# A change to a kernel

A Trainium2 kernel in Tile for eight cores. Each change is traced through the code before it is run; then its result is given, and at the end why.

## The inputs

From the reference program:

~~~python
D_MODEL = 1024
BATCH = 1
SEQ = 512
DEPTH = 2
HEAD_DIM = 64
MIX_WIDTH = D_MODEL
N_HEADS_TOTAL = MIX_WIDTH // HEAD_DIM
N_HEADS_DIFF = N_HEADS_TOTAL // 4
N_HEADS_DIL = (N_HEADS_TOTAL - N_HEADS_DIFF) // 2
N_HEADS_NA = N_HEADS_TOTAL - N_HEADS_DIFF - N_HEADS_DIL
DIFF_QK_DIM = HEAD_DIM // 2
DIL_PATTERNS = ((128, 1), (512, 4), (2048, 16))
GRID_W = 64
NA_KH = 8
NA_KW = 16
D_FF = 2816
CONV_W = 3
ROPE_THETA = 10000.0
Q_BLOCK = 128
EPS = 1e-6
NEG = -1e30
kernel_name = "hybrid_diff_dilated_neighborhood_encoder"
_drawn_inputs = setup_float32
def setup_float32(seed: int = 0) -> dict:
    key = jax.random.key(0)
    ks = jax.random.split(key, 16)
    D = D_MODEL
    def nrm(k, shape, s):
        return jax.random.normal(k, shape, jnp.float32) * s
    return {
        "x": nrm(ks[0], (BATCH, SEQ, D), 1.0),
        "c": nrm(ks[1], (BATCH, D), 1.0),
        "w_ada": nrm(ks[2], (DEPTH, D, 6 * D), 0.5 * D ** -0.5),
        "b_ada": nrm(ks[3], (DEPTH, 6 * D), 0.02),
        "g_attn": 1.0 + nrm(ks[4], (DEPTH, D), 0.02),
        "w_in": nrm(ks[5], (DEPTH, D, 3 * MIX_WIDTH), D ** -0.5),
        "diff_lambda": nrm(ks[6], (DEPTH, 4, DIFF_QK_DIM), 0.1),
        "diff_subln": 1.0 + nrm(ks[7], (DEPTH, HEAD_DIM), 0.02),
        "na_rpb": nrm(ks[8], (DEPTH, N_HEADS_NA, 2 * NA_KH - 1, 2 * NA_KW - 1), 0.1),
        "w_out": nrm(ks[9], (DEPTH, MIX_WIDTH, D), MIX_WIDTH ** -0.5),
        "g_ffn": 1.0 + nrm(ks[10], (DEPTH, D), 0.02),
        "w_up": nrm(ks[11], (DEPTH, D, 2 * D_FF), D ** -0.5),
        "conv_w": nrm(ks[12], (DEPTH, CONV_W, D_FF), CONV_W ** -0.5),
        "conv_b": nrm(ks[13], (DEPTH, D_FF), 0.02),
        "w_down": nrm(ks[14], (DEPTH, D_FF, D), D_FF ** -0.5),
        "g_final": 1.0 + nrm(ks[15], (D,), 0.02),
    }
def setup_float32(seed=0):
    import zlib
    import numpy as np
    out = dict(_drawn_inputs(seed))
    spreads = {}
    factors = {'g_attn': 8.0,
     'diff_lambda': 8.0,
     'diff_subln': 8.0,
     'na_rpb': 8.0,
     'g_ffn': 6.884,
     'conv_b': 8.0,
     'g_final': 2.849}
    for name, (base, spread) in spreads.items():
        noise = np.random.default_rng([zlib.crc32(name.encode()), seed]).standard_normal(out[name].shape)
        drawn = base * np.exp(spread * noise) if base else spread * noise
        out[name] = __import__('jax').numpy.asarray(drawn.astype(out[name].dtype))
    for name, factor in factors.items():
        out[name] = (out[name] * factor).astype(out[name].dtype)
    return out
def setup_inputs():
    return {k: jnp.asarray(v).astype(jnp.bfloat16) for k, v in setup_float32(0).items()}
~~~

## The kernel

This version passes the check below. Parts that the changes do not touch are left out, as marked.

~~~python
import math
import numpy as np
import concourse.bass as bass
from concourse import mybir
BF = mybir.dt.bfloat16
F16 = mybir.dt.float16
F32 = mybir.dt.float32
ALU = mybir.AluOpType
ACT = mybir.ActivationFunctionType
AX = mybir.AxisListType
NEG = -1e30
GROUPS = [list(range(8))]
EPS = 1e-6
FL = 1088
P_B = ((0, 256), (256, 512))
P_D = ((0, 240), (240, 384), (384, 512))
F_CUTS = (((0, 120), (120, 240)), ((240, 312), (312, 384)), ((384, 512),))
WARM = {"x": 5}
def input_shard_spec():
    ax = ("core_a", "core_b", "hbm")
    return {
        "w_out": (None, None, ax),
        "w_down": (None, ax, None),
        "conv_w": (None, None, ax),
        "conv_b": (None, ax),
        "g_attn": (None, ax),
        "g_ffn": (None, ax),
        "g_final": (ax,),
    }
def _bf(a):
    import ml_dtypes
    return np.ascontiguousarray(a).astype(ml_dtypes.bfloat16)
# ... lines 33 to 77 left out
def kernel(tc, ins, outs):
# ... lines 79 to 91 left out
    with contextlib.ExitStack() as st:
# ... lines 93 to 96 left out
        scr = [nc.dram_tensor(f"toep{l}", (2, 8, FL), BF, kind="Internal") for l in range(2)]
        def T(shape, dt, name, tag=None):
            return wp.tile(shape, dt, name=name, tag=tag or name)
        def W(shape, dt, tag, bufs=None):
            return wk.tile(shape, dt, tag=tag, name=tag, bufs=bufs)
        def mm(tag="mm"):
            return ps.tile([128, 512], F32, tag=tag, name=tag)
        def after(late, early):
            tc.add_manual_dep(late.ins, early.ins.name, mybir.DependencyInfo(mybir.DependencyClass.Sync, mybir.DependencyReason.DATA), reason="keep the DMA queues short for an exchange")
        st.enter_context(tc.manual_schedule(engines={mybir.EngineType.PE, mybir.EngineType.Activation, mybir.EngineType.DVE, mybir.EngineType.SP}))
        wada = [[None] * 6 for l in range(2)]
        def load_ada(l, i, q=sp):
            src = ins["w_ada"][l].rearrange("(p j) (s e f) -> p j s e f", j=8, s=6, e=8)
            wada[l][i] = wp.tile([128, 8, 128], BF, name=f"wada{l}{i}", tag="wada", bufs=10)
            q.dma_start(out=wada[l][i][:], in_=src[:, :, i, bass.ds(pid, 1), :].rearrange("p j e f -> p j (e f)"))
# ... lines 112 to 114 left out
        def load_x(t, q):
            q.dma_start(out=x_n[t][:], in_=ins["x"][0, t * 128:(t + 1) * 128, :])
# ... lines 117 to 129 left out
        dlam = T([128, 2, 128], BF, "dlam")
        pool.dma_start(out=dlam[:], in_=ins["diff_lambda"].rearrange("l a b -> l (a b)").rearrange("(o l) f -> o l f", o=1).to_broadcast([128, 2, 128]))
        subl = T([128, 2, 64], BF, "subl")
        pool.dma_start(out=subl[:], in_=ins["diff_subln"].rearrange("(o l) f -> o l f", o=1).to_broadcast([128, 2, 64]))
        pool.dma_start(out=vec[14:16], in_=ins["g_ffn"][:, :])
        pool.dma_start(out=vec[16:17], in_=ins["g_final"].rearrange("(a f) -> a f", a=1))
        cvec = T([8, 352], BF, "cvec")
        pool.dma_start(out=cvec[0:6], in_=ins["conv_w"].rearrange("l j f -> (l j) f"))
        pool.dma_start(out=cvec[6:8], in_=ins["conv_b"][:, :])
        CHS = ((0, 128), (128, 128), (256, 96))
        win = [T([128, 8, 384], BF, f"win{l}") for l in range(2)]
        def load_win(l, which=(2, 3, 0, 1, 4, 5), gate=None):
            src = ins["w_in"][l].rearrange("(r p) f -> p r f", p=128)
            qa, qb = 64 * pid, 64 * pid + 768 * hiB
            offs = (qa + 1792 * hiA, 768 + qb, 256 + qa + 1920 * hiA, 1152 + qb, 512 + qa + 2048 * hiA, 1536 + qb)
            for i in which:
                o = nc.s_assert_within(offs[i], 0, 3008, skip_runtime_bounds_check_because="pid is in range(8), so every head offset lies in w_in")
                d = sp.dma_start(out=win[l][:, :, 64 * i:64 * i + 64], in_=src[:, :, bass.ds(o, 64)])
                if gate is not None:
                    after(d, gate)
                    gate = None
# ... lines 151 to 156 left out
        def scr_toep(l):
            s = scr[l]
            for dst, h0, n in ((s[1, 6:8], 0, 2), (s[0, 4:8], 2, 4)):
                sp.dma_start(
                    out=dst[:, 49:49 + 15 * 64].rearrange("h (a b) -> h a b", a=15)[:, :, 0:31],
                    in_=ins["na_rpb"][l, h0:h0 + n])
        def load_toep(l):
            for sl in range(2):
                row = scr[l][sl, bass.ds(pid, 1), :]
                sp.dma_start(out=toep[l][:, sl], in_=bass.AP(row.tensor, row.offset + 1, [[1, 128], [1, 896]]))
# ... lines 167 to 206 left out
        wide = T([128, 512], F16, "wide")
        pool.memset(wide[:], 1.0)
        def warm(n):
            if n:
                w = mm()
                for i in range(n):
                    pe.matmul(w[:], lhsT=ones_h[:], rhs=wide[:], start=True, stop=True)
# ... lines 214 to 219 left out
        csf = T([128, 8], F32, "csf")
        dve.scalar_tensor_tensor(csf[:], th[:], 1.0, cf[:], ALU.add, ALU.mult)
        dve.tensor_copy(cs[:, 0], csf[:])
        dve.tensor_tensor(cs[:, 1], csf[:], cs[:, 0], ALU.subtract)
# ... lines 224 to 227 left out
        def vec_cols():
            p = pt.tile([128, 4, 128], BF, tag="tp", name="tpv")
            pe.transpose(p[:, 0, 0:14], vec[0:14], idb[0:14, 0:14])
            dve.tensor_copy(vc[:, 0:14], p[:, 0, 0:14])
        xT = T([128, 8, 512], BF, "xT")
        ms0, rcol0, rms0 = T([128, 4], F32, "ms0"), T([128, 4], F32, "rcol0"), T([128, 4], F32, "rms0")
        def x_sq(t):
            xsq = W([128, 1024], BF, "t1")
            act.activation(xsq[:], x_n[t][:], ACT.Square, accum_out=ms0[:, t:t + 1])
        def x_tr(t):
            p = pt.tile([128, 8, 128], BF, tag="tp", name="tpx")
            for r in range(8):
                pe.transpose(p[:, r], x_n[t][:, 128 * r:128 * r + 128], idb[:])
            if t == 3:
                act.activation(xT[:, 0:4, 128 * t:128 * t + 128], p[:, 0:4], ACT.Copy)
                dve.tensor_copy(xT[:, 4:8, 128 * t:128 * t + 128], p[:, 4:8])
            else:
                dve.tensor_copy(xT[:, :, 128 * t:128 * t + 128], p[:])
        mod = [T([128, 6], F32, f"mod{l}") for l in range(2)]
        gsc = [T([128, 2], F32, f"gsc{l}") for l in range(2)]
        def ada(l, c0, c1, before=None, a=None):
            a = mm() if a is None else a
            if before:
                before()
            n = c1 - c0
            for i in range(c1 - 1, c0 - 1, -1):
                for j in range(8):
                    pe.matmul(a[:, 2 * (i - c0):2 * (i - c0) + 2], lhsT=wada[l][i][:, j], rhs=cs[:, :, j], start=j == 0, stop=j == 7)
            return a
        def ada_post(l, c0, c1, a):
            n = c1 - c0
            s2 = W([128, 6], F32, "ada2", 2)
            av = a[:, 0:2 * n].rearrange("p (n t) -> p n t", t=2)
            dve.tensor_tensor(s2[:, 0:n], av[:, :, 0], vc[:, 6 * l + c0:6 * l + c1], ALU.add)
            dve.tensor_tensor(mod[l][:, c0:c1], av[:, :, 1], s2[:, 0:n], ALU.add)
            for i in (1, 4):
                if c0 <= i < c1:
                    k = 0 if i == 1 else 1
                    dve.scalar_tensor_tensor(gsc[l][:, k:k + 1], mod[l][:, i:i + 1], 1.0, vc[:, 12 + 2 * k + l:13 + 2 * k + l], ALU.add, ALU.mult)
        def gather(dst, src, pat, stream):
            with tc.collective(replica_groups=GROUPS, shared_outs=[d[:] for d in dst], sems=len(dst), stream=stream) as cc:
                for d, s, p_, sem in zip(dst, src, pat, cc.sems):
                    n = cc.remote_dma_broadcast_einops(d[:], s[:], remote_sem=sem, repeat=p_)
                    cc.wait_inc(sem, n, acquire=[d[:]])
        AG = "R p f -> S p R f"
# ... lines 273 to 275 left out
        m0, m0g = T([128, 2], F32, "m0"), T([128, 8, 2], F32, "m0g")
        dve.tensor_copy(m0[:, 0:1], gsc[0][:, 0:1])
        m0i = dve.tensor_copy(m0[:, 1:2], mod[0][:, 0:1])
        gather([m0g], [m0], [AG], "s0")
        load_later(m0i)
# ... lines 281 to 289 left out
        rot16 = T([128, 128], F16, "rot16")
        warm(WARM["x"])
        dve.tensor_scalar(ms0[:], ms0[:], 1.0 / 1024, EPS, ALU.mult, ALU.add)
        pool.tensor_tensor(rcol0[:], ms0[:], mhalf[:, 0:4], ALU.pow)
        def x_norms2(rp0):
            dve.tensor_tensor(rms0[:], ms0[:], rcol0[:], ALU.mult)
            for t in range(4):
                dg_ = W([128, 128], F32, "dg32", 4)
                dve.tensor_scalar(dg_[:], ident[:], rcol0[:, t:t + 1], None, ALU.mult)
                pe.matmul(rp0[:, 128 * t:128 * t + 128], lhsT=ones_f[:], rhs=dg_[:], start=True, stop=True)
                dve.tensor_scalar(drms0[:, t], id16[:], rms0[:, t:t + 1], None, ALU.mult)
            dve.tensor_copy(rot16[:], rotT)
        def x_norms3(rp0):
            act.activation(rstd0[:], rp0[:], ACT.Copy)
            pool.tensor_tensor(cosr[:], cosT, rstd0[:], ALU.mult)
            pool.tensor_tensor(sinr[:], sinT, rstd0[:], ALU.mult)
        lamn, gv = T([128, 2], F32, "lamn"), T([128, 2, 64], F32, "gv")
        isd = mskT[:, 3:4]
        mexp = T([128, 1], F32, "mexp")
        cwc = T([128, 3, 8], F32, "cwc")
        pool.memset(cwc[:], 0.0)
        wsum = T([128, 2, 3], F32, "wsum")
        cdd = [T([128, 9, 128], F16, f"cd{l}") for l in range(2)]
        def conv_diag(l):
            for k in range(3):
                for j in range(3):
                    pool.tensor_scalar(cdd[l][:, 3 * k + j, :], id16[:], cwc[:, k, 3 * l + j:3 * l + j + 1], None, ALU.mult)
        X = T([128, 512], F32, "X")
        def small_consts():
            p = pt.tile([128, 4, 128], BF, tag="tp", name="tpv2")
# ... lines 320 to 326 left out
            for l in range(2):
                dve.tensor_reduce(wsum[:, l], cwc[:, :, 3 * l:3 * l + 3], AX.X, ALU.add)
            for l in range(2):
                lam_init = 0.8 - 0.6 * math.exp(-0.3 * l)
                pr = W([128, 2, 32], F32, "lpr")
                pool.tensor_tensor(pr[:, 0], dlam[:, l, 0:32], dlam[:, l, 32:64], ALU.mult)
                pool.tensor_tensor(pr[:, 1], dlam[:, l, 64:96], dlam[:, l, 96:128], ALU.mult)
                sm = W([128, 2], F32, "lsm")
                dve.tensor_reduce(sm[:], pr[:], AX.X, ALU.add)
                ex = W([128, 2], F32, "lex")
                act.activation(ex[:], sm[:], ACT.Exp)
                df = W([128, 1], F32, "ldf")
                dve.scalar_tensor_tensor(df[:], ex[:, 1:2], -lam_init, ex[:, 0:1], ALU.add, ALU.subtract)
                dve.tensor_tensor(lamn[:, l:l + 1], df[:], isd, ALU.mult)
                g1 = W([128, 64], F32, "lg1")
                pool.tensor_scalar(g1[:], subl[:, l], 1.0 - lam_init, -1.0, ALU.mult, ALU.add)
                pool.tensor_scalar(gv[:, l], g1[:], isd, 1.0, ALU.mult, ALU.add)
        def x_own():
            p = pt.tile([128, 4, 128], BF, tag="tp", name="tpo")
            for t in range(4):
                pe.transpose(p[:, t], xo[:, t], idb[:])
            act.activation(X[:], p[:].rearrange("p a b -> p (a b)"), ACT.Copy)
        shf, shg = T([128, 8, 1], F16, "shf"), T([128, 8, 2], F16, "shg")
        def send_shifts(l):
            if l == 0:
                shs = T([128, 1], F16, "shs0")
                dve.tensor_copy(shs[:], mod[0][:, 3:4])
                gather([shf], [shs], [AG], "s0")
            else:
                shs = T([128, 2], F16, "shs1")
                dve.tensor_copy(shs[:], mod[1][:, 0:4:3])
                gather([shg], [shs], [AG], "s0")
        def ffn_bias(l):
            bgu = T([128, 2, 3], F32, f"bgu{l}")
            cb = T([128, 3], F32, f"cb{l}")
            g = T([128, 3, 514], F16, f"g{l}", "g")
            pool.memset(bgu[:], 0.0)
            b = mm()
            for s in range(2):
                for k, (o, n) in enumerate(CHS):
                    for r in range(8):
                        pe.matmul(b[0:n, 3 * s + k:3 * s + k + 1], lhsT=wup[l][:, r, s, o:o + n], rhs=(shg[:, r, 1:2] if l else shf[:, r]), start=r == 0, stop=r == 7)
                yield
            bv_ = b[:, 0:6].rearrange("p (s k) -> p s k", s=2)
# ... lines 371 to 374 left out
            dve.tensor_tensor(cb[:], wsum[:, l], bgu[:, 0], ALU.mult)
            dve.tensor_tensor(cb[:], cb[:], cwc[:, :, 6 + l], ALU.add)
            yield bgu, cb, cdd[l], g
        def qkv_bias(l, sh):
            b = mm()
            for r in range(8):
                pe.matmul(b[:, 0:384], lhsT=sh(r).to_broadcast([128, 128]), rhs=win[l][:, r], start=r == 0, stop=r == 7)
            o = T([128, 384], F16, f"bqkv{l}", "bqkv")
            act.activation(o[:], b[:, 0:384], ACT.Copy)
            return o
        def rope0_mul(q):
            t1, t2 = W([128, 512], F32, "t1"), W([128, 512], F32, "t2")
            dve.tensor_tensor(t1[:], q[:], cosr[:], ALU.mult)
            dve.tensor_tensor(t2[:], q[:], sinr[:], ALU.mult)
            return t1, t2
        def rope0_mm(tt, dst, s0, s1):
            pe.matmul(dst[:, s0:s1], lhsT=ident[:], rhs=tt[0][:, s0:s1], start=True, stop=False)
            pe.matmul(dst[:, s0:s1], lhsT=rotT, rhs=tt[1][:, s0:s1], start=False, stop=True)
        def vt(l, vq, rb, s0, s1):
            dve.tensor_tensor(vT[:, s0:s1], vq[:, s0:s1], rb, ALU.mult)
        def v_tiles(v):
            tp = pt.tile([128, 4, 128], F16, tag="tp", name="tpvt")
            for k in range(4):
                pe.transpose(tp[:, k], vT[:, 128 * k:128 * k + 128], id16[:])
            act.activation(v[:], tp[:], ACT.Copy)
        class Attn:
            def __init__(self, l, kst, qs, v, oT, bv=None):
                self.bv = bv
                self.l, self.kst, self.qs, self.v, self.oT = l, kst, qs, v, oT
                self.s, self.e, self.nm, self.sm, self.rc, self.x = {}, {}, {}, {}, {}, {}
            def S(self, t, u):
                sl = slice(128 * t, 128 * t + 128)
                bo = 384 - 128 * t
                s = self.s[t, u] = mm()
                slot = 0 if u < 2 else 1
                if u != 1:
                    pe.matmul(s[:], lhsT=anti[:], rhs=toep[self.l][:, slot, bo:bo + 512], start=True, stop=False)
                pe.matmul(s[:], lhsT=self.qs[u][:, sl], rhs=self.kst[slot][:], start=u == 1, stop=True)
            def M(self, t, u):
                if u == 0:
                    self.nm[t] = W([128, 3], F32, "nm", 4)
                    self.sm[t] = W([128, 3], F32, "sm", 4)
                dve.tensor_reduce(self.nm[t][:, u:u + 1], self.s[t, u][:], AX.X, ALU.max, negate=True)
            def E(self, t, u):
                e = self.e[t, u] = W([128, 512], F16, "e", 7)
                act.activation(e[:], self.s[t, u][:], ACT.Exp, bias=self.nm[t][:, u:u + 1], accum_out=self.sm[t][:, u:u + 1])
            def prep(self, t):
                rc = self.rc[t] = W([128, 3], F32, "rc", 4)
                dve.reciprocal(rc[:], self.sm[t][:])
                d0, d1 = W([128, 128], F16, "d0", 3), W([128, 128], F16, "d1", 3)
                dve.tensor_scalar(d0[:], id16[:], rc[:, 0:1], None, ALU.mult)
                dve.tensor_scalar(d1[:], id16[:], rc[:, 1:2], lamn[:, self.l:self.l + 1], ALU.mult, ALU.mult)
                self.x[t, "d"] = d0, d1
            def TB(self, t):
                tb = self.x[t, "tb"] = pt.tile([128, 4, 128], F16, tag="tp", name="tpb")
                for k in range(4):
                    pe.transpose(tb[:, k], self.e[t, 2][:, 128 * k:128 * k + 128], id16[:])
            def TA(self, t):
                ta = self.x[t, "ta"] = pt.tile([128, 4, 128], F32, tag="tp", name="tpa")
                d0, d1 = self.x[t, "d"]
                for k in range(4):
                    ks = slice(128 * k, 128 * k + 128)
                    pe.matmul(ta[:, k], lhsT=self.e[t, 0][:, ks], rhs=d0[:], start=True, stop=False)
                    pe.matmul(ta[:, k], lhsT=self.e[t, 1][:, ks], rhs=d1[:], start=False, stop=True)
            def pB(self, t):
                p = self.x[t, "pB"] = W([128, 4, 128], F16, "pT", 4)
                dve.tensor_copy(p[:], self.x[t, "tb"][:])
            def pA(self, t):
                p = self.x[t, "pA"] = W([128, 4, 128], F16, "pT", 4)
                act.activation(p[:], self.x[t, "ta"][:], ACT.Copy)
            def PV(self, t):
                o = self.x[t, "o"] = mm()
                for s, pT in ((1, self.x[t, "pB"]), (0, self.x[t, "pA"])):
                    for k in range(4):
                        pe.matmul(o[:, 64 * s:64 * s + 64], lhsT=pT[:, k], rhs=self.v[:, k, 64 * s:64 * s + 64], start=k == 0, stop=k == 3 and not (self.bv and s == 0))
                if self.bv:
                    pe.matmul(o[:, 0:64], lhsT=id16[:], rhs=self.bv[0][:], start=False, stop=True)
            def c1a(self, t):
                o = self.x[t, "o"]
                o16 = self.x[t, "o16"] = W([128, 128], F16, "o16", 3)
                sq = W([128, 64], F32, "osq", 2)
                ss = self.x[t, "ss"] = W([128, 1], F32, "oss", 3)
                act.activation(sq[:], o[:, 0:64], ACT.Square, accum_out=ss[:])
            def c1b(self, t):
                o, o16 = self.x[t, "o"], self.x[t, "o16"]
                f1 = self.x[t, "f1"] = W([128, 1], F32, "f1", 3)
                dve.tensor_scalar(f1[:], self.x[t, "ss"][:], 1.0 / 64, EPS, ALU.mult, ALU.add)
                pool.tensor_tensor(f1[:], f1[:], mexp[:], ALU.pow)
                if self.bv:
                    dve.scalar_tensor_tensor(o16[:, 64:128], o[:, 64:128], self.rc[t][:, 2:3], self.bv[1], ALU.mult, ALU.add)
                else:
                    dve.tensor_scalar(o16[:, 64:128], o[:, 64:128], self.rc[t][:, 2:3], None, ALU.mult)
            def c2a(self, t):
                o, o16 = self.x[t, "o"], self.x[t, "o16"]
                dve.scalar_tensor_tensor(o16[:, 0:64], o[:, 0:64], self.x[t, "f1"][:], gv[:, self.l], ALU.mult, ALU.mult)
            def c2b(self, t):
                tp = self.x[t, "tp"] = self.x[t, "o"][:, 256:320].bitcast(F16)
                pe.transpose(tp, self.x[t, "o16"][:], id16[:])
            def c2c(self, t):
                act.activation(self.oT[t // 2][:, 128 * (t % 2):128 * (t % 2) + 128], self.x[t, "tp"], ACT.Copy)
            def it(self, t, mid=None, scores=True, hook=None):
                if t < 3:
                    self.S(t + 1, 0)
                if scores:
                    self.M(t, 0)
                    self.E(t, 0)
                if t >= 2:
                    self.c1b(t - 2)
                if t >= 1:
                    self.prep(t - 1)
                    self.TB(t - 1)
                if t >= 2:
                    self.c2a(t - 2)
                    self.c2b(t - 2)
                if t >= 1:
                    self.TA(t - 1)
                if scores:
                    self.M(t, 1)
                if t >= 2:
                    self.c2c(t - 2)
                if mid:
                    mid()
                if scores:
                    self.E(t, 1)
                if hook:
                    hook()
                if t < 3:
                    self.S(t + 1, 1)
                if t >= 1:
                    self.pA(t - 1)
                    self.pB(t - 1)
                if scores:
                    self.M(t, 2)
                if t >= 1:
                    self.PV(t - 1)
                if scores:
                    self.E(t, 2)
                if t >= 1:
                    self.c1a(t - 1)
                if t < 3:
                    self.S(t + 1, 2)
        def norm_send(l, kind, s0, s1, stream):
            n = s1 - s0
            nt = (n + 127) // 128
            nm = f"{l}{kind}{s0}"
            gi = 0 if kind == "a" else 1
            y = T([128, n], F16, "y" + nm, f"y{kind}{s0}")
            dve.tensor_scalar(y[:], X[:, s0:s1], gsc[l][:, gi:gi + 1], None, ALU.mult)
            yg, sg = T([128, 8, n], F16, "yg" + nm, f"yg{s0}" if kind == "f" else {0: "wl", 240: "dg0", 384: "x_n2"}[s0]), T([128, 8, nt], F32, "sg" + nm, f"sg{kind}{s0}")
            gather([yg], [y], [AG], stream)
            sq = W([128, 272], BF, "xsq1")
            act.activation(sq[:, 0:n], X[:, s0:s1], ACT.Square)
            def stats():
                q = mm()
                s_ = T([128, nt], F32, "ss" + nm, f"ss{kind}{s0}")
                nf = n // 128
                if n % 128:
                    pool.memset(s_[:], 1.0)
                for j in range(nt):
                    m = min(128, n - 128 * j)
                    pe.matmul(q[0:m, j:j + 1], lhsT=sq[:, 128 * j:128 * j + m], rhs=ones_b[:, 0:1], start=True, stop=True)
                dve.tensor_scalar(s_[:, 0:nf], q[:, 0:nf], EPS / 8, None, ALU.add)
                if n % 128:
                    dve.tensor_scalar(s_[0:n % 128, nf:nt], q[0:n % 128, nf:nt], EPS / 8, None, ALU.add)
                gather([sg], [s_], [AG], stream + "s")
            return yg, sg, stats
        def norm_red(sg, n):
            nt = (n + 127) // 128
            ms, rc = W([128, 4], F32, "msr", 3), W([128, 4], F32, "rcs", 3)
            dve.tensor_reduce(ms[:, 0:nt], sg[:].rearrange("p r t -> p t r"), AX.X, ALU.add)
            pool.tensor_tensor(rc[:, 0:nt], ms[:, 0:nt], mhalf[:, 0:nt], ALU.pow)
            return ms, rc, nt
        def norm_diag(mr):
            ms, rc, nt = mr
            dg_ = W([128, 2, 128], F16, "dg16", 3)
            for j in range(nt):
                dve.tensor_scalar(dg_[:, j], id16[:], rc[:, j:j + 1], None, ALU.mult)
            return dg_
        def norm_diag_act(mr):
            ms, rc, nt = mr
            dg_ = W([128, 2, 128], F16, "dg16", 3)
            for j in range(nt):
                act.activation(dg_[:, j], id16[:], ACT.Copy, scale=rc[:, j:j + 1])
            return dg_
        def rope_bias():
            p = mm()
            for i in range(2):
                pe.matmul(p[:, i:i + 1], lhsT=bb1[:, 128 * i:128 * i + 128], rhs=id16[:, 0:1], start=True, stop=True)
            bc = T([128, 2], F16, "bc")
            dve.tensor_copy(bc[:], p[:, 0:2])
            yield
            p2 = mm()
            pe.matmul(p2[:, 0:2], lhsT=rot16[:], rhs=bc[:], start=True, stop=True)
            bc2 = T([128, 4], F32, "bc2")
            dve.tensor_copy(bc2[:, 0:2], p[:, 0:2])
            dve.tensor_copy(bc2[:, 2:4], p2[:, 0:2])
            o = T([128, 2, 512], F16, "ropb", "sinr")
            yield
            for i in range(2):
                t_ = W([128, 512], F16, "t1")
                dve.tensor_scalar(t_[:], sinT, bc2[:, 2 + i:3 + i], None, ALU.mult)
                dve.scalar_tensor_tensor(o[:, i], cosT, bc2[:, i:i + 1], t_[:], ALU.mult, ALU.add)
                yield
            b2 = T([128, 64], F16, "bvA")
            dve.scalar_tensor_tensor(b2[:], bb1[:, 256:320], lamn[:, 1:2], bb1[:, 256:320], ALU.mult, ALU.add)
            yield o, b2
        def norm_rows(dg_, n):
            b = mm()
            for j in range(0, n, 128):
                m = min(128, n - j)
                pe.matmul(b[:, j:j + m], lhsT=ones_h[:], rhs=dg_[:, j // 128, 0:m], start=True, stop=True)
            rb = W([128, 272], F32, "rb", 2)
            act.activation(rb[:, 0:n], b[:, 0:n], ACT.Copy)
            return rb
        def finish_send(i, s0, s1, cuts, stream):
            n = s1 - s0
            nt = len(cuts)
            m = cuts[0][1] - cuts[0][0]
            xq = W([128, 272], BF, "xsq1")
            act.activation(xq[:, 0:n], xfin[:, s0:s1], ACT.Square)
            q, q2 = mm(), mm()
            fs32 = T([128, nt, 65], F32, f"fs{i}")
            fs = fs32[:].bitcast(F16)
            for k, (a, b) in enumerate(cuts):
                pe.matmul(q[0:m, 128 * k:128 * k + 128], lhsT=xfin[:, a:b], rhs=gdiag[:], start=True, stop=True)
            for k, (a, b) in enumerate(cuts):
                pe.matmul(q2[0:m, k:k + 1], lhsT=xq[:, a - s0:b - s0], rhs=ones_b[:, 0:1], start=True, stop=True)
            dve.tensor_copy(fs[0:m, :, 0:128], q[0:m, 0:128 * nt].rearrange("p (t f) -> p t f", t=nt))
            dve.tensor_scalar(fs32[0:m, :, 64], q2[0:m, 0:nt], EPS / 8, None, ALU.add)
            fg32 = T([128, 8, nt * 65], F32, f"fg{i}", ("yg0", "yg256", "x_n3")[i])
            mx = m
            gather([fg32[0:mx]], [fs32[0:mx].rearrange("p a b -> p (a b)")], [AG], stream)
            return fg32, nt, cuts, mx
        otn = iter(range(5))
        def finish_recv(st_):
            fg32, nt, cuts, mx = st_
            fv = fg32[:].rearrange("p r (t f) -> p r t f", t=nt)
            fh = fg32[:].bitcast(F16).rearrange("p r (t f) -> p r t f", t=nt)
            rf, ssf = W([128, 3], F32, "rf", 2), W([128, 3], F32, "ssf", 2)
            dve.tensor_reduce(ssf[0:mx, 0:nt], fv[0:mx, :, :, 64].rearrange("p r t -> p t r"), AX.X, ALU.add)
            pool.tensor_tensor(rf[0:mx, 0:nt], ssf[0:mx, 0:nt], mhalf[0:mx, 0:nt], ALU.pow)
            for k, (a, b) in enumerate(cuts):
                ot = T([128, 8, 128], BF, f"ot{a}", ("wl", "dg0", "wh", "xT", "og0")[next(otn)])
                dve.tensor_scalar(ot[0:mx], fh[0:mx, :, k, 0:128], rf[0:mx, k:k + 1], None, ALU.mult)
                e = 1 if k and a < cuts[k - 1][1] else 0
                (sp, act)[k % 2].dma_start(out=outs[0][0, a + e:b, :], in_=ot[e:mx].rearrange("p r f -> p (r f)"))
        gdiag = T([128, 128], F16, "gdiag")
        xfin = T([128, 512], F16, "xfin", "vT")
        pend = None
        vT = T([128, 512], F16, "vT")
        for l in range(2):
            v = T([128, 4, 128], F16, f"v{l}", "v")
            qs = [T([128, 512], F16, f"qs{l}{u}", f"qs{u}") for u in range(3)]
            if l == 0:
# ... lines 629 to 632 left out
                def w_split(i):
                    cs_ = slice(128 * i, 128 * i + 128)
                    for r in range(8):
                        if r == 0 and i == 1:
                            dve.tensor_scalar(wh[:, r, cs_], win[0][:, r, cs_], m0g[:, r, 0:1], None, ALU.mult)
                        else:
                            act.activation(wh[:, r, cs_], win[0][:, r, cs_], ACT.Copy, scale=m0g[:, r, 0:1])
                        if i < 2:
                            dve.scalar_tensor_tensor(wl[:, r, cs_], win[0][:, r, cs_], m0g[:, r, 0:1], wh[:, r, cs_], ALU.mult, ALU.subtract)
                def proj_w(i, q, r0, r1):
                    for r in range(r0, r1):
                        pe.matmul(q[:], lhsT=wh[:, r, 128 * i:128 * i + 128], rhs=xT[:, r], start=r == 0, stop=False)
                        if i < 2:
                            pe.matmul(q[:], lhsT=wl[:, r, 128 * i:128 * i + 128], rhs=xT[:, r], start=False, stop=False)
                def proj_b(i, q):
                    pe.matmul(q[:], lhsT=bb[:, 128 * i:128 * i + 128], rhs=drms0[:].rearrange("p a b -> p (a b)"), start=False, stop=True)
                kst = [T([128, 512], F16, f"kst{l}{s}", f"kst{s}") for s in range(2)]
                def q_piece(s0, s1):
                    for u in range(3):
                        a_, b_ = (slice(0, 64), slice(64, 128)) if u < 2 else (slice(64, 128), slice(0, 64))
                        act.activation(qs[u][a_, s0:s1], qr[a_, s0:s1], ACT.Copy, scale=mskT[a_, u:u + 1])
                        dve.tensor_copy(qs[u][b_, s0:s1], qs[u][a_, s0:s1])
# ... lines 655 to 670 left out
                rope0_mm(tk, kr, 0, 512)
                dve.tensor_tensor(toep[0][:], toep[0][:], cmT[:], ALU.add)
                w_split(2)
                tq = rope0_mul(qp)
                rope0_mm(tq, qr, *P_B[0])
                act.activation(kst[0][0:64], kr[0:64], ACT.Copy)
                act.activation(kst[1][64:128], kr[64:128], ACT.Copy)
                dve.tensor_tensor(kst[0][64:128], kr[0:64], kst[0][0:64], ALU.subtract)
                dve.tensor_tensor(kst[1][0:64], kr[64:128], kst[1][64:128], ALU.subtract)
                q_piece(*P_B[0])
                vp = mm()
                proj_w(2, vp, 0, 5)
                def v_rest():
                    proj_w(2, vp, 5, 8)
                    proj_b(2, vp)
                    conv_diag(0)
            else:
# ... lines 688 to 690 left out
                def qkv_mm(p, which, r0=0, r1=8):
                    s0, s1 = P_D[p]
                    for i in which:
                        for r in range(r0, r1):
                            pe.matmul(pq[i][:, s0:s1], lhsT=win[1][:, r, 128 * i:128 * i + 128], rhs=pend[p][0][:, r], start=r == 0, stop=r == 7)
                def rows(b, o, dg_, n):
                    for j in range(0, n, 128):
                        m = min(128, n - j)
                        pe.matmul(b[:, o + j:o + j + m], lhsT=ones_h[:], rhs=dg_[:, j // 128, 0:m], start=True, stop=True)
                def rope_mul(i, s0, s1):
                    n = s1 - s0
                    t1, t2 = W([128, 512], F16, "t1"), W([128, 512], F16, "t2")
                    dve.tensor_tensor(t1[:, 0:n], pq[i][:, s0:s1], cosT[:, s0:s1], ALU.mult)
                    dve.tensor_tensor(t2[:, 0:n], pq[i][:, s0:s1], sinT[:, s0:s1], ALU.mult)
                    return t1, t2
                def rope_mm(tt, n):
                    kr = pt.tile([128, 512], F32, tag="tp", name="tpkr")
                    pe.matmul(kr[:, 0:n], lhsT=id16[:], rhs=tt[0][:, 0:n], start=True, stop=False)
                    pe.matmul(kr[:, 0:n], lhsT=rot16[:], rhs=tt[1][:, 0:n], start=False, stop=True)
                    return kr
                rbL = T([128, 512], F32, "rbL", "cosr")
                def kq_ev(i, kr, s0, s1):
                    n = s1 - s0
                    qt = W([128, 272], F16, "qt", 2)
                    dve.tensor_tensor(qt[:, 0:n], kr[:, 0:n], rbL[:, s0:s1], ALU.mult)
                    dst = k16[:, s0:s1] if i else qt[:, 0:n]
                    return qt, dve.tensor_tensor(dst, qt[:, 0:n], rbk[:, i, s0:s1], ALU.add)
                def q_sel(qt, s0, s1, on_act):
                    n = s1 - s0
                    for u in range(3):
                        if on_act:
                            act.activation(qs[u][:, s0:s1], qt[:, 0:n], ACT.Copy, scale=mskT[:, u:u + 1])
                        else:
                            dve.tensor_scalar(qs[u][:, s0:s1], qt[:, 0:n], mskT[:, u:u + 1], None, ALU.mult)
                def v_mm(p, r0, r1):
                    s0, s1 = P_D[p]
                    for r in range(r0, r1):
                        pe.matmul(pq[2][:, s0:s1], lhsT=win[1][:, r, 256:384], rhs=pend[p][0][:, r], start=r == 0, stop=r == 7)
                i0 = norm_red(pend[0][1], 240)
                qa1 = absorb_mm(1, dg1)
                pend[1] = absorb_up(1, qa1)
                qkv_mm(0, (1,))
                pend[1][2]()
                n0 = norm_diag_act(i0)
                qa2 = absorb_mm(2, dg2)
                pend[2] = absorb_up(2, qa2)
                b0 = mm()
                rows(b0, 0, n0, 240)
                act.activation(rbL[:, 0:240], b0[:, 0:240], ACT.Copy)
                tk = rope_mul(1, 0, 240)
                qkv_mm(0, (0,))
                krk = rope_mm(tk, 240)
                pend[2][2]()
                i1 = norm_red(pend[1][1], 144)
                tq = rope_mul(0, 0, 240)
                qkv_mm(1, (1,))
                krq = rope_mm(tq, 240)
                n1 = norm_diag_act(i1)
                kq_ev(1, krk, 0, 240)
                qkv_mm(2, (1,))
                i2 = norm_red(pend[2][1], 128)
                b1 = mm()
                rows(b1, 0, n1, 144)
                tk = rope_mul(1, 240, 512)
                n2 = norm_diag_act(i2)
                krk = rope_mm(tk, 272)
                rows(b1, 144, n2, 128)
                act.activation(rbL[:, 240:512], b1[:, 0:272], ACT.Copy)
                qt, _ = kq_ev(0, krq, 0, 240)
                q_sel(qt, 0, 240, True)
                qkv_mm(1, (0,))
                v_mm(0, 0, 8)
                _, kgate = kq_ev(1, krk, 240, 512)
                load_rest(1, kgate)
            oT = [T([128, 256], F16, f"oT{l}{h}", f"oT{h}") for h in range(2)]
            og = [None, None]
            yc = [None, None]
            def send_o(h):
                og[h] = T([128, 8, 256], F16, f"og{l}{h}", f"og{h}")
                gather([og[h]], [oT[h]], [AG], f"b{h}")
            def out_proj(h):
                s0, s1 = P_B[h]
                q = mm()
                for r in range(8):
                    pe.matmul(q[:, 0:256], lhsT=wout[l][:, r], rhs=og[h][:, r], start=r == 0, stop=r == 7)
                dve.scalar_tensor_tensor(X[:, s0:s1], q[:, 0:256], mod[l][:, 2:3], X[:, s0:s1], ALU.mult, ALU.add)
                yc[h] = norm_send(l, "f", s0, s1, f"c{h}")
            u = T([128, 3, 512], F16, f"u{l}", "u")
            a = T([128, 3, 512], F16, f"a{l}", "a")
            def up_mm(h, ks, ss=(0, 1)):
                s0, s1 = P_B[h]
                yg = yc[h][0]
                qq = []
                for k in ks:
                    o, m = CHS[k]
                    for s in ss:
                        q = mm()
                        for r in range(8):
                            pe.matmul(q[0:m, 0:256], lhsT=wup[l][:, r, s, o:o + m], rhs=yg[:, r], start=r == 0, stop=r == 7)
                        qq.append((q, k, s))
                return qq
            def up_ev(h, qq, rb, only=(0, 1)):
                s0, s1 = P_B[h]
                for q, k, s in qq:
                    if s not in only:
                        continue
                    m = CHS[k][1]
                    dst = g[0:m, k, 1 + s0:1 + s1] if s == 0 else u[0:m, k, s0:s1]
                    dve.tensor_tensor(dst, q[0:m, 0:256], rb[0:m, 0:256], ALU.mult)
            zz = {}
            def glu_a(h, k):
                d0, d1 = P_D[h]
                nd = d1 - d0
                m = CHS[k][1]
                z = mm()
                for j in range(3):
                    pe.matmul(z[0:m, 0:nd], lhsT=cd[0:m, 3 * k + j, 0:m], rhs=g[0:m, k, d0 + j:d1 + j], start=j == 0, stop=j == 2)
                t_ = W([128, 240], F32, "tz", 4)
                act.activation(t_[0:m, 0:nd], z[0:m, 0:nd], ACT.Tanh, bias=cb[0:m, k:k + 1])
                zc = W([128, 240], F32, "zc", 4)
                act.activation(zc[0:m, 0:nd], z[0:m, 0:nd], ACT.Identity, bias=cb[0:m, k:k + 1])
                zz[h, k] = t_, zc
            def glu_b(h, k):
                d0, d1 = P_D[h]
                nd = d1 - d0
                m = CHS[k][1]
                t_, zc = zz[h, k]
                dve.scalar_tensor_tensor(t_[0:m, 0:nd], t_[0:m, 0:nd], 1.0, zc[0:m, 0:nd], ALU.add, ALU.mult)
                dve.scalar_tensor_tensor(a[0:m, k, d0:d1], u[0:m, k, d0:d1], bgu[0:m, 1, k:k + 1], t_[0:m, 0:nd], ALU.add, ALU.mult)
            def down(h, acts=(1, 3, 5, 7)):
                d0, d1 = P_D[h]
                nd = d1 - d0
                dp = T([128, 8, nd], F16, f"dp{l}{h}", ("wl", "wh", "x_n0")[h])
                for j in range(8):
                    q = mm()
                    for k, (o, m) in enumerate(CHS):
                        pe.matmul(q[:, 0:nd], lhsT=wdn[l][0:m, k, 128 * j:128 * j + 128], rhs=a[0:m, k, d0:d1], start=k == 0, stop=k == 2)
                    if j in acts:
                        act.activation(dp[:, j], q[:, 0:nd], ACT.Copy)
                    else:
                        dve.tensor_copy(dp[:, j], q[:, 0:nd])
                dg = T([128, 8, nd], F16, f"dg{l}{h}", ("dg0", "xT", "x_n1")[h])
                with tc.collective(replica_groups=GROUPS, shared_outs=[dg[:]], sems=1, stream=f"d{h}") as cc:
                    (sem,) = cc.sems
                    k = cc.remote_dma_broadcast_einops(dg[:], dp[:], remote_sem=sem, rearrange="R p S f -> S p R f")
                    cc.wait_inc(sem, k, acquire=[dg[:]])
                return dg
            def absorb_mm(h, dg):
                d0, d1 = P_D[h]
                nd = d1 - d0
                q = mm()
                for r in range(8):
                    pe.matmul(q[:, 0:nd], lhsT=id16[:], rhs=dg[:, r], start=r == 0, stop=r == 7)
                return q
            def absorb_up(h, q, l=l):
                d0, d1 = P_D[h]
                nd = d1 - d0
                dve.scalar_tensor_tensor((xfin if l else X)[:, d0:d1], q[:, 0:nd], mod[l][:, 5:6], X[:, d0:d1], ALU.mult, ALU.add)
                if l == 0:
                    return norm_send(1, "a", d0, d1, f"a{h}")
                return finish_send(h, d0, d1, F_CUTS[h], f"f{h}")
            at = Attn(l, kst, qs, v, oT, (bvA, bb1[:, 320:384]) if l else None)
            for u_ in range(3):
                at.S(0, u_)
            if l == 0:
                at.S(1, 0)
                rope0_mm(tq, qr, *P_B[1])
                at.M(0, 0)
                at.E(0, 0)
                at.M(0, 1)
                at.E(0, 1)
                am = ada(0, 2, 6, a=pt.tile([128, 512], F32, tag="tp", name="tpam"))
                at.S(1, 1)
                at.M(0, 2)
                at.E(0, 2)
                at.M(1, 0)
                at.E(1, 0)
                at.M(1, 1)
                at.E(1, 1)
                ada_post(0, 2, 6, am)
                send_shifts(0)
                v_rest()
                at.S(1, 2)
                q_piece(*P_B[1])
                vt(0, vp, rstd0[:], 0, 512)
                at.M(1, 2)
                v_tiles(v)
                at.E(1, 2)
                at.it(1, scores=False)
                x_own()
            else:
                qkv_mm(2, (0,))
                at.M(0, 0)
                at.E(0, 0)
                tq = rope_mul(0, 240, 512)
                v_mm(1, 0, 8)
                krq = rope_mm(tq, 272)
                at.M(0, 1)
                at.E(0, 1)
                qt, _ = kq_ev(0, krq, 240, 512)
                q_sel(qt, 240, 512, False)
                v_mm(2, 0, 8)
                at.S(1, 0)
                at.M(0, 2)
                at.S(1, 1)
                at.E(0, 2)
                vt(1, pq[2], rbL[:], 0, 512)
                at.S(1, 2)
                v_tiles(v)
                at.it(1)
            at.it(2)
            warm(1)
            am = []
            def hook3():
                warm(2)
                if l == 0:
                    am.append(ada(1, 0, 6))
            at.it(3, lambda: send_o(0), hook=hook3)
            warm(3)
            if l == 0:
                ada_post(1, 0, 6, am[0])
                send_shifts(1)
            at.c1b(2)
            at.prep(3)
            at.TB(3)
            warm(2)
            at.c2a(2)
            at.c2b(2)
            at.TA(3)
            at.c2c(2)
            at.pB(3)
            at.pA(3)
            warm(1)
            out_proj(0)
            at.PV(3)
            at.c1a(3)
            at.c1b(3)
            fb = ffn_bias(l)
            if l == 0:
                bb1 = qkv_bias(1, lambda r: shg[:, r, 0:1])
            else:
                warm(5)
            yc[0][2]()
            at.c2a(3)
            next(fb)
            at.c2b(3)
            at.c2c(3)
            send_o(1)
            if l == 0:
                rbg = rope_bias()
                next(rbg)
            next(fb)
            bgu, cb, cd, g = next(fb)
            warm(3)
            if l == 0:
                next(rbg)
                conv_diag(1)
            else:
                dve.tensor_scalar(gdiag[:], id16[:], vc[:, 16:17], None, ALU.mult)
            q0 = up_mm(0, (0,))
            dg_ = norm_diag(norm_red(yc[0][1], 256))
            rb = norm_rows(dg_, 256)
            up_ev(0, q0, rb)
            if l == 0:
                next(rbg)
            q1 = up_mm(0, (1,))
            out_proj(1)
            up_ev(0, q1, rb)
            if l == 0:
                next(rbg)
            glu_a(0, 0)
            q2 = up_mm(0, (2,))
            yc[1][2]()
            glu_b(0, 0)
            up_ev(0, q2, rb)
            if l == 0:
                rbk, bvA = next(rbg)
            glu_a(0, 1)
            glu_a(0, 2)
            q0 = up_mm(1, (0,))
            glu_b(0, 1)
            glu_b(0, 2)
            if l == 0:
                dve.tensor_tensor(toep[1][:], toep[1][:], cmT[:], ALU.add)
            dg_ = norm_diag(norm_red(yc[1][1], 256))
            dg0 = down(0)
            rb = norm_rows(dg_, 256)
            up_ev(1, q0, rb)
            q1 = up_mm(1, (1,))
            glu_a(1, 0)
            up_ev(1, q1, rb)
            glu_b(1, 0)
            q2 = up_mm(1, (2,), (0,))
            glu_a(1, 1)
            up_ev(1, q2, rb)
            q2 = up_mm(1, (2,), (1,))
            glu_b(1, 1)
            glu_a(1, 2)
            up_ev(1, q2, rb)
            qa0 = absorb_mm(0, dg0)
            glu_b(1, 2)
            for k in range(3):
                glu_a(2, k)
            if l == 0:
                r0 = absorb_up(0, qa0)
            dg1 = down(1, range(8))
            glu_b(2, 0)
            glu_b(2, 1)
            glu_b(2, 2)
            if l == 0:
                r0[2]()
            dg2 = down(2)
            if l:
                r0 = absorb_up(0, qa0)
            if l == 0:
                pend = [r0, None, None]
            else:
                f1_ = absorb_up(1, absorb_mm(1, dg1))
                f2_ = absorb_up(2, absorb_mm(2, dg2))
# ... lines 1010 to 1013 left out
~~~

## The check

Each version is built for the chip and then run in the instruction-level simulator with its race detector on. The run must end, and the outputs must be finite and agree with the reference within bounds. A version can fail by a data race, a semaphore race, a deadlock, NaN or inf, wrong values, a read of memory that it has not written, or a refusal by the build. The simulator fills memory that was never written with NaN and refuses most reads of bytes that still belong to an earlier tile. Tile gives a tile its slot at its first write; tiles of one tag take their slots in the order in which the code first writes them, while other ready work may be reordered; a deadlock over slots is found when the kernel is built. The race detector takes semaphore waits and drains, with what follows from them, as order. Queue order serves between TensorE's matmuls and transposes, except in the row-tile case below; on another engine it does not order a compute instruction's write after an earlier compute instruction's read, whatever the distance. It also counts as data races, when nothing orders them, two engines on one PSUM bank and 32-partition quadrant, reads included; two matmuls from different row tiles of one tiling mode into one bank and quadrant; and two Pool instructions in which different Q7 cores both read or both write the same 16 partitions, the cores being counted from each operand's start partition. A wait on an engine's compute instruction covers its earlier compute instructions. Most reads of SBUF or PSUM bytes last written under another tensor's name are refused, padding included.

## Change 1, to the kernel above

~~~diff
--- before.py
+++ after.py
@@ -513,15 +513,25 @@
                     self.c1a(t - 1)
                 if t < 3:
                     self.S(t + 1, 2)
-        def norm_send(l, kind, s0, s1, stream):
+        gX = T([128, 512], F32, "gX")
+        gm = T([128, 4], F32, "gm")
+        def pre_y(l, kind, s0=0, s1=512):
+            gi = 0 if kind == "a" else 1
+            mi = 2 if kind == "f" else 5
+            ml = l if kind == "f" else l - 1
+            if s0 == 0:
+                pool.tensor_tensor(gm[:, 2 * l + gi - 1:2 * l + gi], gsc[l][:, gi:gi + 1], mod[ml][:, mi:mi + 1], ALU.mult)
+            pool.tensor_scalar(gX[:, s0:s1], X[:, s0:s1], gsc[l][:, gi:gi + 1], None, ALU.mult)
+        def norm_send(l, kind, s0, s1, stream, q, mcol):
             n = s1 - s0
             nt = (n + 127) // 128
             nm = f"{l}{kind}{s0}"
             gi = 0 if kind == "a" else 1
             y = T([128, n], F16, "y" + nm, f"y{kind}{s0}")
-            dve.tensor_scalar(y[:], X[:, s0:s1], gsc[l][:, gi:gi + 1], None, ALU.mult)
+            dve.scalar_tensor_tensor(y[:], q[:, 0:n], gm[:, 2 * l + gi - 1:2 * l + gi], gX[:, s0:s1], ALU.mult, ALU.add)
             yg, sg = T([128, 8, n], F16, "yg" + nm, f"yg{s0}" if kind == "f" else {0: "wl", 240: "dg0", 384: "x_n2"}[s0]), T([128, 8, nt], F32, "sg" + nm, f"sg{kind}{s0}")
             gather([yg], [y], [AG], stream)
+            dve.scalar_tensor_tensor(X[:, s0:s1], q[:, 0:n], mcol, X[:, s0:s1], ALU.mult, ALU.add)
             sq = W([128, 272], BF, "xsq1")
             act.activation(sq[:, 0:n], X[:, s0:s1], ACT.Square)
             def stats():
@@ -768,13 +778,16 @@
             def send_o(h):
                 og[h] = T([128, 8, 256], F16, f"og{l}{h}", f"og{h}")
                 gather([og[h]], [oT[h]], [AG], f"b{h}")
-            def out_proj(h):
-                s0, s1 = P_B[h]
+            def out_mm(h):
                 q = mm()
                 for r in range(8):
                     pe.matmul(q[:, 0:256], lhsT=wout[l][:, r], rhs=og[h][:, r], start=r == 0, stop=r == 7)
-                dve.scalar_tensor_tensor(X[:, s0:s1], q[:, 0:256], mod[l][:, 2:3], X[:, s0:s1], ALU.mult, ALU.add)
-                yc[h] = norm_send(l, "f", s0, s1, f"c{h}")
+                return q
+            def out_ev(h, q):
+                s0, s1 = P_B[h]
+                yc[h] = norm_send(l, "f", s0, s1, f"c{h}", q, mod[l][:, 2:3])
+                if l == 0 and h:
+                    pre_y(1, "a", s0, s1)
             u = T([128, 3, 512], F16, f"u{l}", "u")
             a = T([128, 3, 512], F16, f"a{l}", "a")
             def up_mm(h, ks, ss=(0, 1)):
@@ -845,9 +858,9 @@
             def absorb_up(h, q, l=l):
                 d0, d1 = P_D[h]
                 nd = d1 - d0
-                dve.scalar_tensor_tensor((xfin if l else X)[:, d0:d1], q[:, 0:nd], mod[l][:, 5:6], X[:, d0:d1], ALU.mult, ALU.add)
                 if l == 0:
-                    return norm_send(1, "a", d0, d1, f"a{h}")
+                    return norm_send(1, "a", d0, d1, f"a{h}", q, mod[0][:, 5:6])
+                dve.scalar_tensor_tensor(xfin[:, d0:d1], q[:, 0:nd], mod[l][:, 5:6], X[:, d0:d1], ALU.mult, ALU.add)
                 return finish_send(h, d0, d1, F_CUTS[h], f"f{h}")
             at = Attn(l, kst, qs, v, oT, (bvA, bb1[:, 320:384]) if l else None)
             for u_ in range(3):
@@ -878,6 +891,7 @@
                 at.E(1, 2)
                 at.it(1, scores=False)
                 x_own()
+                pre_y(0, "f")
             else:
                 qkv_mm(2, (0,))
                 at.M(0, 0)
@@ -897,6 +911,7 @@
                 vt(1, pq[2], rbL[:], 0, 512)
                 at.S(1, 2)
                 v_tiles(v)
+                pre_y(1, "f")
                 at.it(1)
             at.it(2)
             warm(1)
@@ -906,22 +921,22 @@
                 if l == 0:
                     am.append(ada(1, 0, 6))
             at.it(3, lambda: send_o(0), hook=hook3)
-            warm(3)
-            if l == 0:
-                ada_post(1, 0, 6, am[0])
-                send_shifts(1)
             at.c1b(2)
             at.prep(3)
             at.TB(3)
-            warm(2)
+            oq = out_mm(0)
             at.c2a(2)
-            at.c2b(2)
             at.TA(3)
-            at.c2c(2)
             at.pB(3)
             at.pA(3)
+            at.c2b(2)
+            at.c2c(2)
+            out_ev(0, oq)
+            if l == 0:
+                ada_post(1, 0, 6, am[0])
+                send_shifts(1)
+                pre_y(1, "a", 0, 256)
             warm(1)
-            out_proj(0)
             at.PV(3)
             at.c1a(3)
             at.c1b(3)
@@ -954,7 +969,7 @@
             if l == 0:
                 next(rbg)
             q1 = up_mm(0, (1,))
-            out_proj(1)
+            out_ev(1, out_mm(1))
             up_ev(0, q1, rb)
             if l == 0:
                 next(rbg)
~~~

### Trace

1. The hunks in order.
 - Hunk 1: new tiles `gX` [128,512] F32 and `gm` [128,4] F32; new Pool function `pre_y`; `norm_send` takes PSUM tile `q` and `mcol`, forms `y` from `q` and `gX`, and updates `X` after the gather.
 - Hunk 2: `out_proj` becomes `out_mm` (PE, one "mm" tile) and `out_ev`, which also calls `pre_y(1,"a",256,512)` for layer 0, h=1.
 - Hunk 3: `absorb_up` of layer 0 passes `q` and `mod[0][:, 5:6]`; layer 1 writes `xfin` directly.
 - Hunks 4 and 5: `pre_y(0,"f")` after `x_own()`, and `pre_y(1,"f")` before layer 1's `at.it(1)`.
 - Hunk 6: after `at.it(3)`, `out_mm(0)` moves up, `c2b(2)` and `c2c(2)` move down, `ada_post(1,0,6)` and `send_shifts(1)` move after `out_ev(0)`, and two warm tiles go.
 - Hunk 7: `out_ev(1, out_mm(1))` at the old place.

2. Algebra. The old `y` was (q·m + X)·g. The new one is q·`gm` + `gX` with `gm` = g·m and `gX` = X·g. The column 2l+gi-1 gives 0 for (0,f), 1 for (1,a), 2 for (1,f): no sharing, all inside 4. `mi`/`ml` give mod[0] column 2, mod[0] column 5, mod[1] column 2, which match the three `mcol` values. All of it is F32 until the F16 output, so only rounding differs.

3. First writes for (0,f). `pre_y(0,"f")` reads `gsc[0][:,1:2]`, `mod[0][:,2:3]` and X. `ada_post(0,2,6,am)` ran before, with i=4 inside 2..6, so it wrote gsc column 1 and mod columns 2..5. `x_own` writes all 512 columns of X just before. `gX` is therefore written in full before `out_ev(0)` reads columns 0:256.

4. Are the (1,a) values ready? In layer 0 the new order is `out_ev(0)`, `ada_post(1,0,6)`, `send_shifts(1)`, `pre_y(1,"a",0,256)`. X[0:256] is already updated by `norm_send`; `gsc[1][:,0]` comes from `ada_post` with i=1; gm column 1 is formed because s0 is 0. Columns 256:512 still hold the (0,f) product until `out_ev(1)` has read them, and then its own `pre_y` replaces them from the updated X. Absorb h=0 reads 0:240, h=1 reads 240:384 across both halves, h=2 reads 384:512: each column was written under (1,a). The Pool overwrite of 0:256 follows a DVE read of the same tile, a WAR pair that Tile tracks through tile access history and guards with a semaphore.

5. Which `absorb_up` runs in layer 1 for `qa1` and `qa2`? Those calls stand above layer 1's `def absorb_up`, so the name still holds layer 0's function with default l=0. It takes the branch `norm_send(1, "a", ...)` with mod[0] column 5, as needed. After them X is complete, and `pre_y(1,"f")` comes later, past `load_rest` and `v_tiles`. It overwrites `gX` only after those DVE reads and uses `gsc[1]` column 1 and `mod[1]` column 2, both from `ada_post(1,0,6)`. At the end of layer 1 `xfin` is formed from X as before.

6. Operand legality. `dve.scalar_tensor_tensor(y[:], q[:, 0:n], gm[...], gX[...])` has one tensor from PSUM and one from SBUF; the Trainium skill's PSUM page allows VectorE at most one PSUM tensor input, and pointer scalars do not count. The Pool work touches `X`, `gX`, `gm`, `gsc`, `mod`, all SBUF, with a [128,1] F32 pointer scalar of the same form as `conv_diag` uses. All operands start at partition 0 with 128 rows, so core k stays on its own 16 partitions and no two cores share a group.

7. Could the delayed `X` update corrupt a reader? In `norm_send` the send reads `y` only. The ACT Square reads X after the DVE write in program order, with a semaphore from Tile. The two reads of `q` are both DVE; the bank is not touched by ACT, and PE cannot reuse the slot until the second read releases it. No bank collision arises.

8. Slots around the move. From `hook3` the "mm" first writes are warm, `am`, o(2) from `PV(2)`, `oq`; the next is `warm(1)` after `ada_post`. So at most `am`, o(2) and `oq` are held together, once E(3,2) has freed the scores. The "mm" count is in left-out lines. In `S` the kernel already has score tiles s(t,2), s(t+1,0) and s(t+1,1) waiting while `PV(t-1)` allocates o(t-1): M(t,2) precedes PV, but E(t,2), which releases s(t,2), follows it. That is four live tiles with o(t-1), so three fit.

9. Engine order cycle? PE now runs TB(3), `out_mm(0)`, TA(3), c2b(2). `out_mm(0)` needs og[0], sent in `it(3)` after c2c(1); no later instruction of any core is needed for that send. TA(3) needs prep(3), earlier on DVE. DVE runs prep(3), c2a(2), pB(3), then `y`. ACT runs pA(3), c2c(2), then Square. pB(3) needs TB(3), before `out_mm(0)`; c2c(2) needs c2b(2), after TA(3). "tp" still holds only TB(3) and TA(3) together, the pair that `it` holds. Every edge points back in trace order.

10. The removed block. `ada_post(1)` and `send_shifts(1)` now follow `out_ev(0)`. The first readers of `shg` are `qkv_bias(1, ...)` and layer 1's `ffn_bias`, both later; `bb1` is later too. Stream "s0" follows "c0" identically on all cores, with distinct streams. The layer-1 pass skips these calls. Part of `ffn_bias` and all of `load_rest` are left out and nothing is concluded from them.

11. Pool is not in the manual schedule, so `pre_y` may be reordered with other ready Pool work; could a send sit behind it for ever? `pre_y` waits only for DVE or ACT writes traced before it, and the y sends wait for `y`, which precedes the X write that the (1,a) `pre_y` calls read. `out_ev(1)` needs send_o(1), traced earlier. No wait runs backwards.

12. Space. `gX` adds 2048 bytes per partition and `gm` 16 before padding. The existing total cannot be formed, since tiles and pool sizes are left out; the heavy tag sharing leaves some doubt.

13. Weighing. The riskiest new access is the Pool rewrite of `gX` between the two halves. It is closed by `pre_y(1, "a", 0, 256)` standing after `out_ev(0, oq)`, and by `if l == 0 and h: pre_y(1, "a", s0, s1)` standing after `norm_send`. No printed line shows a stale value, a cycle or an illegal operand. The remaining risks are unseen space and slot counts. The forecast is a pass.

Verdict before the run: it passes the check (chance of passing: 80 in 100).

### Result

The version passed the check.

## Why change 1 passed

A near version read memory that it had not written, or went out of bounds:

~~~text
concourse.bass_interp.WorkerFailure: Worker process crashed during simulation: 1 (exit code 1), 2 (exit code 1), 3 (exit code 1), 4 (exit code 1), 5 (exit code 1), 6 (exit code 1), 7 (exit code 1), 8 (exit code 1)
Worker 1 raised RuntimeError: Attempt to read data for sbuf tensor gsc1_182 (id: 45) accessed memory that's uninitialized
(The other workers' errors are in this exception's `raised`, and on stderr.)
~~~

From that version to this one:

~~~diff
--- before.py
+++ after.py
@@ -787,5 +787,5 @@
                 s0, s1 = P_B[h]
                 yc[h] = norm_send(l, "f", s0, s1, f"c{h}", q, mod[l][:, 2:3])
-                if l == 0:
+                if l == 0 and h:
                     pre_y(1, "a", s0, s1)
             u = T([128, 3, 512], F16, f"u{l}", "u")
@@ -936,4 +936,5 @@
                 ada_post(1, 0, 6, am[0])
                 send_shifts(1)
+                pre_y(1, "a", 0, 256)
             warm(1)
             at.PV(3)
~~~

The easiest place to break was the first read of `gsc[1]`. `pre_y(1, "a", ...)` reads `gsc[l][:, gi:gi + 1]`, which is column 0 of `gsc[1]`. The only printed writer of that column is `ada_post(1, 0, 6, am[0])`, in its i = 1 pass. In this version `out_ev(0, oq)` comes first, then `ada_post`, `send_shifts(1)` and `pre_y(1, "a", 0, 256)`, so the column is written before it is read.

The near version had `if l == 0:` in `out_ev`. There `out_ev(0, oq)` itself called `pre_y(1, "a", 0, 256)`, ahead of `ada_post`. With s0 equal to 0, the read for `gm` came first. The message names `gsc1_182` as uninitialized, which fits. `if l == 0 and h:` leaves only the second half in `out_ev`, and by then `ada_post` has run.

The added call also keeps the other order: it follows `out_ev(0, oq)`, whose `y` still needs the (0,"f") contents of `gX[:, 0:256]` and whose later DVE write updates `X`.

The deciding rule, from the message and the check: for most reads, the bytes of a tile that are read must have been written before. Tile orders the accesses that the code traces; it cannot make a read wait for a write traced after it.

On a chip. No chip run of this version is shown, and a pass in the simulator leaves that open.

The trace in hindsight. Step 4 decided it: it puts `pre_y(1,"a",0,256)` after `ada_post(1,0,6)` and names the i=1 write of `gsc[1][:,0]`. Step 11 is false in "waits only for DVE or ACT writes": `pre_y` also waits for DVE reads, because it overwrites `gX` that `y` has read, as step 4 itself says. Those reads are traced earlier, so the absence of a cycle stands. Step 13 names the line after `out_ev(0, oq)` for `gX`, but leaves out that it must also follow `ada_post`.

Step 8's "four live tiles" is an inference: `E(t,2)` does not depend on `PV(t-1)`, so those four at once are not forced at that point, and the "mm" count is left out. The pass settles the doubts over slots and over step 12's space in the build.

To carry over. When a precomputed product is hoisted into a shared helper, check for each call, half by half, that every scale column it reads is written earlier in the code, and that the buffer it overwrites has had its last read.
